# Double-buffered scratch for the squares of the final RMSNorm on the Scalar engine

A Trainium2 kernel in raw Bass, reviewed for correctness before it was run.

## The reference

~~~python
import jax, jax.numpy as jnp
from jax import lax
import numpy as np
D_MODEL = 1024
BATCH = 1
SEQ = 128
DEPTH = 1
DEC_BATCH = 1
DEC_SEQ = 1024
PAST_LEN = 256
GRID_W = 64
A_HEADS = 4
A_HEAD_DIM = 64
A_WIDTH = A_HEADS * A_HEAD_DIM
CHUNK = 128
POOL_WINDOWS = (2, 4, 8, 16)
POOL_GROUP = 64
B_WIDTH = len(POOL_WINDOWS) * POOL_GROUP
C_HEADS = 8
QK_NOPE = 64
QK_ROPE = 32
V_DIM = 64
Q_LORA = 384
KV_LORA = 256
C_WIDTH = C_HEADS * V_DIM
MIX_WIDTH = A_WIDTH + B_WIDTH + C_WIDTH
ROPE_AXIS = QK_ROPE // 2
ROPE_THETA = 10000.0
Q_BLOCK = 128
ATTN_SCALE = (QK_NOPE + QK_ROPE) ** -0.5
OFF_U = 0
OFF_V = OFF_U + A_WIDTH
OFF_P = OFF_V + A_WIDTH
OFF_CQ = OFF_P + B_WIDTH
OFF_CKV = OFF_CQ + Q_LORA
OFF_KR = OFF_CKV + KV_LORA
PROJ_COLS = OFF_KR + QK_ROPE
N_EXPERTS = 16
EXPERT_FF = 1024
EC_CAPACITY = 2
NORM_EPS = 1e-6
kernel_name = "hybrid_diffusion_ec_mla_step"
def rmsnorm(x, g):
    xf = x.astype(jnp.float32)
    y = xf * lax.rsqrt(jnp.mean(xf * xf, axis=-1, keepdims=True) + NORM_EPS)
    return y.astype(x.dtype) * g
def axial_rope_tables(n, dtype):
    rows = n // GRID_W
    row = jnp.repeat(jnp.arange(rows), GRID_W).astype(jnp.float32)
    col = jnp.broadcast_to(jnp.arange(GRID_W), (rows, GRID_W)).reshape(-1).astype(jnp.float32)
    inv = 1.0 / (ROPE_THETA ** (jnp.arange(0, ROPE_AXIS, 2, dtype=jnp.float32) / ROPE_AXIS))
    ang_r = row[:, None] * inv[None, :]
    ang_c = col[:, None] * inv[None, :]
    return (jnp.cos(ang_r).astype(dtype), jnp.sin(ang_r).astype(dtype),
            jnp.cos(ang_c).astype(dtype), jnp.sin(ang_c).astype(dtype))
def rotate(x, cos, sin):
    h = ROPE_AXIS // 2
    x1, x2 = x[..., :h], x[..., h:]
    return jnp.concatenate([x1 * cos - x2 * sin, x1 * sin + x2 * cos], axis=-1)
def axial_rope(x, tabs):
    cos_r, sin_r, cos_c, sin_c = tabs
    return jnp.concatenate([rotate(x[..., :ROPE_AXIS], cos_r, sin_r),
                            rotate(x[..., ROPE_AXIS:], cos_c, sin_c)], axis=-1)
def chunk_mlp(u, v, w_s, b_s):
    b, n, _ = u.shape
    nc = n // CHUNK
    vc = v.reshape(b, nc, CHUNK, A_HEADS, A_HEAD_DIM)
    s = jnp.einsum('hpq,bcqhd->bcphd', w_s, vc) + b_s.T[:, :, None]
    return u * s.reshape(b, n, A_WIDTH)
def multiscale_pool(p, w_pool, pool_scale):
    b, n, _ = p.shape
    pf = p.astype(jnp.float32)
    cs = jnp.concatenate([jnp.zeros((b, 1, B_WIDTH), jnp.float32), jnp.cumsum(pf, axis=1)], axis=1)
    t = jnp.arange(n)
    outs = []
    for g, w in enumerate(POOL_WINDOWS):
        sl = slice(g * POOL_GROUP, (g + 1) * POOL_GROUP)
        left = w // 2
        right = w - 1 - left
        lo = jnp.clip(t - left, 0, n)
        hi = jnp.clip(t + right + 1, 0, n)
        seg = cs[..., sl]
        mean = (seg[:, hi] - seg[:, lo]) / (hi - lo).astype(jnp.float32)[None, :, None]
        diff = (mean - pf[..., sl]).astype(p.dtype)
        outs.append(jnp.einsum('bnc,cd->bnd', diff, w_pool[g]))
    return jnp.concatenate(outs, axis=-1) * pool_scale
def attention(q, k, v):
    b, nq, h, dq = q.shape
    nb = nq // Q_BLOCK
    qb = q.reshape(b, nb, Q_BLOCK, h, dq).transpose(1, 0, 2, 3, 4)
    def block(qi):
        s = jnp.einsum('bqhd,bkhd->bhqk', qi, k).astype(jnp.float32) * ATTN_SCALE
        pr = jax.nn.softmax(s, axis=-1).astype(v.dtype)
        return jnp.einsum('bhqk,bkhd->bqhd', pr, v)
    o = lax.map(block, qb)
    return o.transpose(1, 0, 2, 3, 4).reshape(b, nq, h * v.shape[-1])
def mla_keys_values(ckv, krope, w_kvb_l):
    b, m, _ = ckv.shape
    kv = jnp.einsum('bmr,rf->bmf', ckv, w_kvb_l).reshape(b, m, C_HEADS, QK_NOPE + V_DIM)
    k_nope, v = kv[..., :QK_NOPE], kv[..., QK_NOPE:]
    k = jnp.concatenate([k_nope, jnp.broadcast_to(krope[:, :, None, :], (b, m, C_HEADS, QK_ROPE))], axis=-1)
    return k, v
def ec_ffn(h, w_router, w1, w3, w2):
    b, n, d = h.shape
    cap = EC_CAPACITY * n // N_EXPERTS
    logits = jnp.einsum('bnd,de->bne', h, w_router).astype(jnp.float32)
    aff = jax.nn.softmax(logits, axis=-1).transpose(0, 2, 1)
    gate, idx = lax.top_k(aff, cap)
    xs = jax.vmap(lambda hb, ib: hb[ib])(h, idx)
    hid = jax.nn.silu(jnp.einsum('becd,edf->becf', xs, w1)) * jnp.einsum('becd,edf->becf', xs, w3)
    y = jnp.einsum('becf,efd->becd', hid, w2) * gate[..., None].astype(h.dtype)
    return jax.vmap(lambda ib, yb: jnp.zeros((n, d), yb.dtype).at[ib.reshape(-1)].add(yb.reshape(-1, d)))(idx, y)
def mixing(h, P, l, ctx):
    b, n, _ = h.shape
    proj = jnp.einsum('bnd,df->bnf', h, P['w_in'][l])
    u = jax.nn.gelu(proj[..., OFF_U:OFF_V])
    va = jax.nn.gelu(proj[..., OFF_V:OFF_P])
    pin = proj[..., OFF_P:OFF_CQ]
    c_q = proj[..., OFF_CQ:OFF_CKV]
    c_kv = proj[..., OFF_CKV:OFF_KR]
    k_rope = proj[..., OFF_KR:PROJ_COLS]
    out_a = chunk_mlp(u, va, P['w_s'][l], P['b_s'][l])
    out_b = multiscale_pool(pin, P['w_pool'][l], P['pool_scale'][l])
    q = jnp.einsum('bnr,rf->bnf', rmsnorm(c_q, P['q_norm_g'][l]), P['w_qb'][l])
    q = q.reshape(b, n, C_HEADS, QK_NOPE + QK_ROPE)
    ckv = rmsnorm(c_kv, P['kv_norm_g'][l])
    if ctx is None:
        all_ckv, all_krope = ckv, k_rope
    else:
        ctx_ckv, ctx_krope = ctx
        tabs = axial_rope_tables(n, h.dtype)
        q_tabs = tuple(t[:, None, :] for t in tabs)
        q = jnp.concatenate([q[..., :QK_NOPE], axial_rope(q[..., QK_NOPE:], q_tabs)], axis=-1)
        all_ckv = jnp.concatenate([ctx_ckv, ckv], axis=1)
        all_krope = jnp.concatenate([ctx_krope, axial_rope(k_rope, tabs)], axis=1)
    k, v = mla_keys_values(all_ckv, all_krope, P['w_kvb'][l])
    out_c = attention(q, k, v)
    mixed = jnp.concatenate([out_a, out_b, out_c], axis=-1)
    return jnp.einsum('bnm,md->bnd', mixed, P['w_out'][l]), ckv, k_rope
def trunk_layer(x, cond, P, l, ctx=None):
    mod = jnp.einsum('bd,df->bf', jax.nn.silu(cond), P['w_ada'][l]) + P['b_ada'][l]
    sh1, sc1, g1, sh2, sc2, g2 = jnp.split(mod[:, None, :], 6, axis=-1)
    h = rmsnorm(x, P['norm1_g'][l]) * (1 + sc1) + sh1
    mix, ckv, krope = mixing(h, P, l, ctx)
    x = x + g1 * mix
    h = rmsnorm(x, P['norm2_g'][l]) * (1 + sc2) + sh2
    x = x + g2 * ec_ffn(h, P['w_router'][l], P['w_e1'][l], P['w_e3'][l], P['w_e2'][l])
    return x, ckv, krope
def setup_inputs(seed: int = 0) -> dict:
    key = jax.random.key(seed)
    ks = jax.random.split(key, 26)
    f32 = jnp.float32
    def nrm(k, shape, scale):
        return jax.random.normal(k, shape, f32) * scale
    return {
        "x_prompt": nrm(ks[0], (BATCH, SEQ, D_MODEL), 1.0),
        "x_sample": nrm(ks[1], (DEC_BATCH, DEC_SEQ, D_MODEL), 1.0),
        "cache_ckv": nrm(ks[2], (DEC_BATCH, DEPTH, PAST_LEN, KV_LORA), 1.0),
        "cache_krope": nrm(ks[3], (DEC_BATCH, DEPTH, PAST_LEN, QK_ROPE), 1.0),
        "c": nrm(ks[4], (DEC_BATCH, D_MODEL), 1.0),
        "c_ctx": nrm(ks[5], (D_MODEL,), 1.0),
        "w_ada": nrm(ks[6], (DEPTH, D_MODEL, 6 * D_MODEL), 0.5 * D_MODEL ** -0.5),
        "b_ada": nrm(ks[7], (DEPTH, 6 * D_MODEL), 0.01),
        "norm1_g": 1.0 + nrm(ks[8], (DEPTH, D_MODEL), 0.05),
        "norm2_g": 1.0 + nrm(ks[9], (DEPTH, D_MODEL), 0.05),
        "w_in": nrm(ks[10], (DEPTH, D_MODEL, PROJ_COLS), D_MODEL ** -0.5),
        "w_s": nrm(ks[11], (DEPTH, A_HEADS, CHUNK, CHUNK), CHUNK ** -0.5),
        "b_s": 1.0 + nrm(ks[12], (DEPTH, A_HEADS, CHUNK), 0.1),
        "w_pool": nrm(ks[13], (DEPTH, len(POOL_WINDOWS), POOL_GROUP, POOL_GROUP), POOL_GROUP ** -0.5),
        "pool_scale": 1.0 + nrm(ks[14], (DEPTH, B_WIDTH), 0.1),
        "q_norm_g": 1.0 + nrm(ks[15], (DEPTH, Q_LORA), 0.05),
        "w_qb": nrm(ks[16], (DEPTH, Q_LORA, C_HEADS * (QK_NOPE + QK_ROPE)), Q_LORA ** -0.5),
        "kv_norm_g": 1.0 + nrm(ks[17], (DEPTH, KV_LORA), 0.05),
        "w_kvb": nrm(ks[18], (DEPTH, KV_LORA, C_HEADS * (QK_NOPE + V_DIM)), KV_LORA ** -0.5),
        "w_out": nrm(ks[19], (DEPTH, MIX_WIDTH, D_MODEL), MIX_WIDTH ** -0.5),
        "w_router": nrm(ks[20], (DEPTH, D_MODEL, N_EXPERTS), D_MODEL ** -0.5),
        "w_e1": nrm(ks[21], (DEPTH, N_EXPERTS, D_MODEL, EXPERT_FF), D_MODEL ** -0.5),
        "w_e3": nrm(ks[22], (DEPTH, N_EXPERTS, D_MODEL, EXPERT_FF), D_MODEL ** -0.5),
        "w_e2": nrm(ks[23], (DEPTH, N_EXPERTS, EXPERT_FF, D_MODEL), EXPERT_FF ** -0.5),
        "final_norm_g": 1.0 + nrm(ks[24], (D_MODEL,), 0.05),
    }
def reference(x_prompt, x_sample, cache_ckv, cache_krope, c, c_ctx, w_ada, b_ada, norm1_g, norm2_g,
              w_in, w_s, b_s, w_pool, pool_scale, q_norm_g, w_qb, kv_norm_g, w_kvb, w_out,
              w_router, w_e1, w_e3, w_e2, final_norm_g):
    P = {'w_ada': w_ada, 'b_ada': b_ada, 'norm1_g': norm1_g, 'norm2_g': norm2_g, 'w_in': w_in,
         'w_s': w_s, 'b_s': b_s, 'w_pool': w_pool, 'pool_scale': pool_scale, 'q_norm_g': q_norm_g,
         'w_qb': w_qb, 'kv_norm_g': kv_norm_g, 'w_kvb': w_kvb, 'w_out': w_out, 'w_router': w_router,
         'w_e1': w_e1, 'w_e3': w_e3, 'w_e2': w_e2}
    cond_ctx = c_ctx[None, :]
    xp = x_prompt
    ckvs = []
    kropes = []
    for l in range(DEPTH):
        xp, ckv_l, krope_l = trunk_layer(xp, cond_ctx, P, l)
        ckvs.append(ckv_l)
        kropes.append(krope_l)
    y_prompt = rmsnorm(xp, final_norm_g)
    new_ckv = jnp.stack(ckvs, axis=1)
    new_krope = jnp.stack(kropes, axis=1)
    xs = x_sample
    for l in range(DEPTH):
        xs, _, _ = trunk_layer(xs, c, P, l, ctx=(cache_ckv[:, l], cache_krope[:, l]))
    y_sample = rmsnorm(xs, final_norm_g)
    return (y_prompt, y_sample, new_ckv, new_krope)
_drawn_inputs = setup_inputs
def setup_inputs(seed=0):
    import zlib
    import numpy as np
    out = dict(_drawn_inputs(seed))
    spreads = {}
    factors = {'cache_ckv': 8.0,
     'cache_krope': 8.0,
     'b_ada': 4.416,
     'norm2_g': 5.258,
     'b_s': 4.629,
     'pool_scale': 4.017,
     'q_norm_g': 8.0}
    for name, (base, spread) in spreads.items():
        noise = np.random.default_rng([zlib.crc32(name.encode()), seed]).standard_normal(out[name].shape)
        drawn = base * np.exp(spread * noise) if base else spread * noise
        out[name] = __import__('jax').numpy.asarray(drawn.astype(out[name].dtype))
    for name, factor in factors.items():
        out[name] = (out[name] * factor).astype(out[name].dtype)
    return out
~~~

## The kernel before

This version failed with a data race:

~~~text
RaceCondition: Single-core race (core 0)
WRITE(mreg) without proper synchronization with prior op WRITE(mreg) which is Activation instruction #746, but this WRITE is only synchronized with Activation instructions through #745.
Prior Instruction I-4099 : ACT Activation wait:S[fin_in0]>=16 out=[dt.float32@mreg_set:[[9216, 128], [1, 1024]], dt.float32@stat_set:[[48, 128], [1, 1]]] in=[dt.float32@wreg_set:[[24576, 128], [1, 1024]], 0, 1, 0] func=ActivationFunctionType.Square  update:S[fss_ok]++1
Current Instruction I-4101 : ACT Activation wait:S[fin_in1]>=16 out=[dt.float32@mreg_set:[[9216, 128], [1, 1024]], dt.float32@stat_set+1:[[48, 128], [1, 1]]] in=[dt.float32@wreg_set+1024:[[24576, 128], [1, 1024]], 0, 1, 0] func=ActivationFunctionType.Square  update:S[fss_ok]++1
~~~

Parts that the change does not touch are left out, as marked.

~~~python
from contextlib import ExitStack
import numpy as np
import concourse.bass as bass
from concourse import mybir
ALU = mybir.AluOpType
ACT = mybir.ActivationFunctionType
F32 = mybir.dt.float32
U32 = mybir.dt.uint32
AX_X = mybir.AxisListType.X
P = 128
D = 1024
KD = D // P
NS, NPR = 1024, 128
T = NS + NPR
NT = T // P
GROUPS = [(0, 512), (512, 512), (1024, 128)]
GTILES = [range(0, 4), range(4, 8), range(8, 9)]
PAST = 256
KEYS = NS + PAST
ALLK = KEYS + NPR
HEADS, NOPE, ROPE, VD = 8, 64, 32, 64
QK = NOPE + ROPE
QL, KVL = 384, 256
SCALE = float(QK) ** -0.5
OFF_V, OFF_P, OFF_CQ, OFF_CKV, OFF_KR, COLS = 256, 512, 768, 1152, 1408, 1440
NE, FF = 16, 1024
CAPS, CAPP = 2 * NS // NE, 2 * NPR // NE
CAP = CAPS + CAPP
EPS = 1e-6
PAD = 8
FLAT = NS + NPR + 4 * PAD
FLAT_AT = [PAD, PAD + 512, NS + 3 * PAD]
RING = 6
V_N1, V_N2, V_C, V_PS, V_QN, V_KN, V_ROWS = 0, 8, 16, 32, 34, 37, 39
def tables():
    eye_ones = np.concatenate([np.eye(P), np.ones((P, P))], 1).astype(np.float32)
    inv = np.zeros((P, 2, FLAT), np.float32)
    for g, w in enumerate((2, 4, 8, 16)):
        left, right = w // 2, w - 1 - w // 2
        for n, at in ((NS, FLAT_AT[0]), (NPR, FLAT_AT[2])):
            t = np.arange(n)
            count = np.clip(t + right + 1, 0, n) - np.clip(t - left, 0, n)
            inv[64 * (g % 2):64 * (g % 2) + 64, g // 2, at:at + n] = 1.0 / count.astype(np.float32)
    axis = ROPE // 2
    freq = (1.0 / (10000.0 ** (np.arange(0, axis, 2, dtype=np.float32) / axis))).astype(np.float32)
    tok = np.arange(NS)
    pos = [(tok // 64).astype(np.float32), (tok % 64).astype(np.float32)]
    cos = np.ones((ROPE, T), np.float32)
    sin = np.zeros((ROPE, T), np.float32)
    for r in range(ROPE):
        ang = pos[r // axis] * freq[r % 8]
        cos[r, :NS] = np.cos(ang)
        sin[r, :NS] = np.sin(ang) * (-1.0 if r % axis < 8 else 1.0)
    q_rope = np.concatenate([np.ones((NOPE, T), np.float32), cos, sin])
    k_rope = np.concatenate([sin, sin, cos, cos])
    return {
        "eye_ones": eye_ones,
        "inv_count": inv.reshape(P, 2 * FLAT),
        "q_rope": q_rope,
        "k_rope": k_rope,
    }
def plan_jobs():
    jobs = [("vecs", "D"), ("w_s", "D")]
    jobs += [("h", g, k, "DA"[k % 2]) for g in range(3) for k in range(KD)]
    jobs += [("ada", 0, "D"), ("mod", 0, "D")]
    jobs += [("va", t, "A") for t in range(NT)]
    jobs += [("u", 0, g, "A") for g in range(3)]
    jobs += [("ada", 1, "D"), ("mod", 1, "D")] + [("g1", c, hf, "D") for c in range(2) for hf in range(2)]
    jobs += [("u", 1, g, "A") for g in range(3)]
    jobs += [("ada", 2, "D"), ("mod", 2, "D")]
    jobs += [("pin", m, g, "D") for m in range(2) for g in range(3)]
    latent = [("ckv", m, g, "D") for g in range(3) for m in range(2)]
    latent += [("cq", m, g, "D") for g in range(3) for m in range(3)] + [("kr", 0, "D")]
    for n, job in enumerate(latent):
        jobs.append(job)
        if n and latent[n - 1][:2] in (("ckv", 1), ("cq", 2)):
            jobs.append(("sskv" if latent[n - 1][0] == "ckv" else "ssq", latent[n - 1][2], "D"))
    jobs += [("kr", g, "D") for g in (1, 2)]
    jobs += [("gate", m, g, "D") for m in range(2) for g in range(3)]
    jobs += [("pool", m, g, "A") for m in range(2) for g in range(3)]
    jobs += [("cache_c", "D"), ("cache_r", "D"), ("new", "D")]
    return jobs
def build(nc, x_prompt, x_sample, cache_ckv, cache_krope, c, c_ctx, w_ada, b_ada, norm1_g, norm2_g,
          w_in, w_s, b_s, w_pool, pool_scale, q_norm_g, w_qb, kv_norm_g, w_kvb, w_out, w_router,
          w_e1, w_e3, w_e2, final_norm_g, eye_ones, inv_count, q_rope, k_rope,
          y_prompt, y_sample, new_ckv, new_krope):
    JOBS = plan_jobs()
    NUM = {j[:-1]: n for n, j in enumerate(JOBS)}
    OUT = [sum(j[-1] == JOBS[n][-1] for j in JOBS[:n + 1]) for n in range(len(JOBS))]
    ctx = ExitStack()
    with ctx:
        def sb(name, shape, dt=F32):
            return ctx.enter_context(nc.sbuf_tensor(name, shape, dt))
        def sem(name):
            return ctx.enter_context(nc.semaphore(name))
        ps = ctx.enter_context(nc.psum_tensor("ps", [P, 8, 512], F32))
        bank = [ps[:, b, :] for b in range(8)]
        wreg = sb("wreg", [P, 24576])
        hreg = sb("hreg", [P, 9216])
        mreg = sb("mreg", [P, 9216])
        creg = sb("creg", [P, 2 * ALLK])
        def view(region, at, *dims):
            n = int(np.prod(dims))
            v = region[:, at:at + n]
            if len(dims) == 2:
                return v.rearrange("p (a b) -> p a b", a=dims[0])
            if len(dims) == 3:
                return v.rearrange("p (a b c) -> p a b c", a=dims[0], b=dims[1])
            return v
        w_in_sb = view(wreg, 0, KD, COLS)
        ada_ring = [view(wreg, 11520 + s * 2048, 2048) for s in range(RING)]
        pin = view(wreg, 11520, 2, FLAT)
        win_sum = [view(wreg, 13888 + s * FLAT, FLAT) for s in range(4)]
        cqT = view(wreg, 18624, 3, T)
        q_mul = view(wreg, 22080, T)
        kr_mul = view(wreg, 23232, T)
        qT = view(wreg, 0, 2, T)
        kT = view(wreg, 2304, 2, ALLK)
        v_sb = view(wreg, 5120, 11, P)
        new_out = view(wreg, 6528, KVL + NOPE)
        cache_c = view(wreg, 6848, 2, KVL)
        cache_r = view(wreg, 7360, 2, P)
        w_out_sb = view(wreg, 8192, KD, D)
        x_again = [view(wreg, 16384 + s * D, D) for s in range(2)]
        x2 = [view(wreg, 18432 + s * D, D) for s in range(2)]
        x2n = [view(wreg, 20480 + s * D, D) for s in range(2)]
        w1 = [view(wreg, s * 4096, KD, 512) for s in range(2)]
        w3 = [view(wreg, 8192 + s * 4096, KD, 512) for s in range(2)]
        w2 = [view(wreg, 16384 + s * 4096, 4, D) for s in range(2)]
        x_fin = [view(wreg, t * D, D) for t in range(NT)]
        hT = view(hreg, 0, KD, T)
        prob = [view(hreg, s * KEYS, KEYS) for s in range(2)]
        probT = view(hreg, 2 * KEYS, 4, KEYS)
        wq_raw = view(hreg, 7680, 3, 2 * QK)
        wq = view(hreg, 8256, 3, 2, P)
        h2T = hT
        y_rows = [view(hreg, s * D, D) for s in range(2)]
        y_rows_p = [view(hreg, 2048 + s * D, D) for s in range(2)]
        final_row = view(hreg, 4096, D)
        x_sb = view(mreg, 0, NT, D)
        mixT = view(mreg, 0, KD, T)
        inv_sb = view(mreg, 2304, 2, FLAT)
        sq = view(mreg, 4864, 4, 512)
        va = view(mreg, 6912, NT, 256)
        x_rows = [view(mreg, s * D, D) for s in range(2)]
        x_rows_p = [view(mreg, 2048 + s * D, D) for s in range(2)]
        xsT = [view(mreg, 4096 + s * KD * CAP, KD, CAP) for s in range(2)]
        yT = view(mreg, 6400, KD, CAP)
        hidT = view(mreg, 7552, KD, CAP)
        silu_h = view(mreg, 8704, 2, CAP)
        fin_junk = view(mreg, 0, D)
        b_rows = view(creg, 0, 3, 512)
        ckvT = view(creg, 0, 2, ALLK)
        aff = view(creg, 0, T)
        logit = view(creg, T, NT, NE)
        prob_e = view(creg, T + 144, NT, NE)
        r_stat = view(creg, T + 288, 4, NT)
        top_val = view(creg, T + 324, CAP)
        top_idx_f = view(creg, T + 468, CAP)
        picked = view(creg, T + 612, 4, NE)
        const = sb("const", [P, 2 * P])
        ident, ones = const[:, 0:P], const[:, P:2 * P]
        vecs = sb("vecs", [P, P])
        vT = sb("vT", [P, V_ROWS])
        cond = sb("cond", [P, KD, 32])
        modT = sb("modT", [P, 2, 48])
        gain1 = sb("gain1", [P, 2, KD])
        gain2 = sb("gain2", [P, 2, KD])
        g1_rows = sb("g1_rows", [P, 2, D])
        bs_sb = sb("bs_sb", [P, 2, P])
        wsT = sb("wsT", [P, 4, P])
        share = sb("share", [P, 512])
        ws_raw = share[:].rearrange("p (h q) -> p h q", h=4)
        wkv = share[:].rearrange("p (k c f) -> p k c f", k=2, c=2)
        w_pool_sb = sb("w_pool_sb", [P, 2, P])
        w_r = sb("w_r", [P, KD, NE])
        rt = sb("rt", [P, 2, 512])
        mod_rows = rt[:, 0, :]
        w_rot = sb("w_rot", [P, KD, ROPE])
        stat = sb("stat", [P, 48])
        top_idx = sb("top_idx", [NE, CAP], U32)
        pick_s = sb("pick_s", [P, NE], U32)
        pick_p = sb("pick_p", [P, NE], U32)
        idx_g = [sb(f"idx_g{s}", [P, 1], U32) for s in range(2)]
        idx_gp = [sb(f"idx_gp{s}", [P, 1], U32) for s in range(2)]
        idx_s = sb("idx_s", [P, 1], U32)
        idx_sp = sb("idx_sp", [P, 1], U32)
        ss_x, rs_x, rx = stat[:, 0:9], stat[:, 9:18], stat[:, 18:27]
        a_max, a_neg, a_sum, a_rec = (stat[:, 28 + 4 * s:32 + 4 * s] for s in range(4))
        ss2, rs2 = stat[:, 44:46], stat[:, 46:48]
        x2_dram = nc.dram_tensor("x2_rows", [T, D], F32, kind="Internal").ap()
        xn_dram = nc.dram_tensor("xn_rows", [T, D], F32, kind="Internal").ap()
        def tok_rows(sample, prompt, t):
            return sample[0, t * P:(t + 1) * P, :] if t < NT - 1 else prompt[0]
        const_in, vecs_in, ws_in, bs_in = sem("const_in"), sem("vecs_in"), sem("ws_in"), sem("bs_in")
        brows_in, wpool_in, w_r_in = sem("brows_in"), sem("wpool_in"), sem("w_r_in")
        x_in = [sem(f"x_in{t}") for t in range(NT)]
        ada_in = [sem(f"ada_in{s}") for s in range(RING)]
        w_in_in = [sem(f"w_in_in{s}") for s in range(3)]
        inv_in, rope_in = sem("inv_in"), sem("rope_in")
        mod_h_d, mod_h_a = sem("mod_h_d"), sem("mod_h_a")
        cleared, pool_cleared = sem("cleared"), sem("pool_cleared")
        ada_mm, job_mm = sem("ada_mm"), sem("job_mm")
        out_d, out_a = sem("out_d"), sem("out_a")
        cond_ok, gain_ok = sem("cond_ok"), sem("gain_ok")
        ssx_ok, var_ok, sqrt_ok, rx_ok, xn_ok = (sem(s) for s in ("ssx_ok", "var_ok", "sqrt_ok", "rx_ok", "xn_ok"))
        wrot_ok, sq_ok, nvar_ok, nsqrt_ok = (sem(s) for s in (
            "wrot_ok", "sq_ok", "nvar_ok", "nsqrt_ok"))
        dve_step, raw_used = sem("dve_step"), sem("raw_used")
        pool_step, diff_ok = sem("pool_step"), sem("diff_ok")
        cache_in, new_st = sem("cache_in"), sem("new_st")
        crope_zero = sem("crope_zero")
        w_out_in = sem("w_out_in")
        wq_in, wkv_in, wq_ok = sem("wq_in"), sem("wkv_in"), sem("wq_ok")
        proj_mm, q_out, k_out, v_out = sem("proj_mm"), sem("q_out"), sem("k_out"), sem("v_out")
        s_mm, max_ok, neg_ok, exp_ok, rec_ok, norm_ok = (sem(s) for s in (
            "s_mm", "max_ok", "neg_ok", "exp_ok", "rec_ok", "norm_ok"))
        t_mm, t_out_a, t_out_d, pv_mm, pv_out = (sem(s) for s in ("t_mm", "t_out_a", "t_out_d", "pv_mm", "pv_out"))
        xa_in = [sem(f"xa_in{s}") for s in range(2)]
        x2_st = [sem(f"x2_st{s}") for s in range(2)]
        xn_st = [sem(f"xn_st{s}") for s in range(2)]
        o_mm, o_out, x2_ok, ss2_ok, var2_ok, sqrt2_ok, rec2_ok, x2n_ok = (sem(s) for s in (
            "o_mm", "o_out", "x2_ok", "ss2_ok", "var2_ok", "sqrt2_ok", "rec2_ok", "x2n_ok"))
        h2_mm, h2_out_a, h2_out_d, lg_mm, lg_out = (sem(s) for s in (
            "h2_mm", "h2_out_a", "h2_out_d", "lg_mm", "lg_out"))
        r_mm, r_step, r_exp = sem("r_mm"), sem("r_step"), sem("r_exp")
        w1_in = [sem(f"w1_in{s}") for s in range(2)]
        w3_in = [sem(f"w3_in{s}") for s in range(2)]
        w2_in = [sem(f"w2_in{s}") for s in range(2)]
        idx_ok, sidx_ok = sem("idx_ok"), sem("sidx_ok")
        rows_in = [sem(f"rows_in{s}") for s in range(2)]
        rows_p_in = [sem(f"rows_p_in{s}") for s in range(2)]
        h_mm, silu_ok, hid_ok, y_mm, y_out, tr_mm, tr_out = (sem(s) for s in (
            "h_mm", "silu_ok", "hid_ok", "y_mm", "y_out", "tr_mm", "tr_out"))
        added, added_p = sem("added"), sem("added_p")
        fin_in = [sem(f"fin_in{t}") for t in range(NT)]
        fin_st = sem("fin_st")
        frow_in = sem("frow_in")
        fss_ok, fvar_ok, fsqrt_ok, frec_ok, fin_ok = (sem(s) for s in (
            "fss_ok", "fvar_ok", "fsqrt_ok", "frec_ok", "fin_ok"))
        def evicted(eng, n):
            eng.wait_ge(out_d if JOBS[n][-1] == "D" else out_a, OUT[n])
        def computed(eng, n):
            if JOBS[n][0] == "ada":
                eng.wait_ge(ada_mm, (JOBS[n][1] + 1) * KD)
            else:
                eng.wait_ge(job_mm, sum(j[0] != "ada" for j in JOBS[:n + 1]))
        block = ctx.enter_context(nc.Block())
        @block.sync
        def _(sp):
            sp.dma_start(const[:], eye_ones).then_inc(const_in, 16)
            for row, src, n in ((V_N1, norm1_g[0], 8), (V_N2, norm2_g[0], 8), (V_C, c[0], 8), (V_C + 8, c_ctx, 8),
                                (V_PS, pool_scale[0], 2), (V_QN, q_norm_g[0], 3), (V_KN, kv_norm_g[0], 2)):
                sp.dma_start(vecs[row:row + n, :], src.rearrange("(n p) -> n p", p=P)).then_inc(vecs_in, 16)
            sp.dma_start(ws_raw, w_s[0].rearrange("h p q -> p h q")).then_inc(ws_in, 16)
            for t in range(NT):
                sp.dma_start(x_sb[:, t, :], tok_rows(x_sample, x_prompt, t)).then_inc(x_in[t], 16)
            def ada_chunk(n):
                r, k = divmod(n, KD)
                if n >= RING:
                    sp.wait_ge(ada_mm, n - RING + 1)
                sp.dma_start(ada_ring[n % RING],
                             w_ada[0, k * P:(k + 1) * P, r * 2048:(r + 1) * 2048]).then_inc(ada_in[n % RING], 16)
            for n in range(6):
                ada_chunk(n)
            sp.wait_ge(cleared, 1)
            for r in range(3):
                for g in range(4):
                    at = r * 2048 + g * 512
                    sp.dma_start(b_rows[32 * g:32 * g + 2, r, :],
                                 b_ada[0:1, at:at + 512].to_broadcast([2, 512])).then_inc(brows_in, 16)
            for n in range(6, 8):
                ada_chunk(n)
            for s, (a, z) in enumerate(((OFF_V, OFF_P), (0, OFF_V), (OFF_P, COLS))):
                sp.dma_start(w_in_sb[:, :, a:z],
                             w_in[0, :, a:z].rearrange("(k p) f -> p k f", p=P)).then_inc(w_in_in[s], 16)
# ... lines 277 to 358 left out
            for t in range(NT):
                sp.dma_start(x_fin[t], x2_dram[t * P:(t + 1) * P, :]).then_inc(fin_in[t], 16)
            for t in range(NT):
                sp.wait_ge(fin_ok, t + 1)
                sp.dma_start(tok_rows(y_sample, y_prompt, t), x_fin[t]).then_inc(fin_st, 16)
            sp.wait_ge(fin_st, 16 * NT)
        @block.tensor
# ... lines 366 to 689 left out
        def _(act):
            act.wait_ge(cleared, 1)
            act.wait_ge(out_d, 1)
            for cnd in range(2):
                a = act.activation(cond[:, :, cnd], vT[:, V_C + 8 * cnd:V_C + 8 * cnd + 8], ACT.Silu)
            a.then_inc(cond_ok, 1)
            for t in range(NT):
                act.wait_ge(x_in[t], 16)
                a = act.activation(hreg[:, t * D:(t + 1) * D], x_sb[:, t, :], ACT.Square, accum_out=ss_x[:, t:t + 1])
                if t in (3, 7, 8):
                    a.then_inc(ssx_ok, 1)
            act.wait_ge(var_ok, 1)
            act.activation(rs_x, rs_x, ACT.Sqrt).then_inc(sqrt_ok, 1)
            squares = 0
            for n, job in enumerate(JOBS):
                kind = job[0]
                o = bank[n % 8]
                if kind in ("ckv", "cq"):
                    g0, gn = GROUPS[job[2]]
                    src = ckvT if kind == "ckv" else cqT
                    at = g0 if job[2] < 2 or kind == "cq" else KEYS
                    evicted(act, n)
                    if squares >= 4:
                        m = squares - 4
                        if m in LAST_SQ:
                            computed(act, NUM[LAST_SQ[m]])
                        else:
                            act.wait_ge(raw_used, 1 + sum(x not in LAST_SQ for x in range(m)))
                    act.activation(sq[:, squares % 4, 0:gn], src[:, job[1], at:at + gn], ACT.Square).then_inc(sq_ok, 1)
                    squares += 1
                if kind in ("sskv", "ssq"):
                    gn = GROUPS[job[1]][1]
                    m = job[1] + (3 if kind == "ssq" else 0)
                    act.wait_ge(nvar_ok, m + 1)
                    act.activation(rt[:, m % 2, 0:gn], rt[:, m % 2, 0:gn], ACT.Sqrt).then_inc(nsqrt_ok, 1)
                if job[-1] != "A":
                    continue
                if kind != "va":
                    computed(act, n)
                if kind == "h":
                    g, k = job[1], job[2]
                    g0, gn = GROUPS[g]
                    a = act.activation(hT[:, k, g0:g0 + gn], o[:, 0:gn], ACT.Copy)
                elif kind == "va":
                    if job[1] == 0:
                        act.wait_ge(gain_ok, 1)
                        evicted(act, NUM[("h", 2, KD - 1)])
                        for k in range(1, KD, 2):
                            for cnd, (x, z) in enumerate(((0, NS), (NS, T))):
                                a = act.activation(hT[:, k, x:z], hT[:, k, x:z], ACT.Identity,
                                                   bias=modT[:, cnd, k:k + 1], scale=gain1[:, cnd, k:k + 1])
                        a.then_inc(mod_h_a, 1)
                    computed(act, n)
                    a = act.activation(va[:, job[1], :], o[:, 0:256], ACT.Gelu_apprx_tanh)
                elif kind == "u":
                    g0, gn = GROUPS[job[2]]
                    a = act.activation(mixT[:, job[1], g0:g0 + gn], o[:, 0:gn], ACT.Gelu_apprx_tanh)
                elif kind == "pool":
                    g0, gn = GROUPS[job[2]]
                    a = act.activation(mixT[:, 2 + job[1], g0:g0 + gn], o[:, 0:gn], ACT.Copy,
                                       scale=vT[:, V_PS + job[1]:V_PS + job[1] + 1])
                a.then_inc(out_a, 1)
            with act.Fori(0, 4) as i:
                for g, (k0, kn) in enumerate(((0, 512), (512, 512), (1024, 384))):
                    act.wait_ge(proj_mm, i * 12 + 7 + g)
                    act.activation(kT[0:64, 0, k0:k0 + kn], bank[g][0:64, 0:kn], ACT.Copy)
                    act.activation(kT[0:64, 1, k0:k0 + kn], bank[g][64:128, 0:kn], ACT.Copy).then_inc(k_out, 1)
                def turned(n, ch):
                    t, j = divmod(n, 2)
                    act.wait_ge(t_mm, i * 50 + 3 * n + ch + 1 if n < 16 else i * 50 + 48 + (n - 16) + 1)
                    w = 512 if n < 16 else P
                    act.activation(probT[:, 2 * (t % 2) + j, ch * 512:ch * 512 + w], bank[6][:, 0:w],
                                   ACT.Copy).then_inc(t_out_a, 1)
                units = 2 * NT
                for n in range(units + 1):
                    if n >= 1:
                        turned(n - 1, 0)
                    if n < units:
                        act.wait_ge(neg_ok, i * 18 + n + 1)
                        if n >= 2:
                            act.wait_ge(t_mm, i * 50 + 3 * (n - 1))
                        w = KEYS if n < 16 else NPR
                        s = 3 * (n % 2)
                        src = ps[:, s:s + 3, :].rearrange("p b f -> p (b f)")[:, 0:w]
                        act.activation(prob[n % 2][:, 0:w], src, ACT.Exp, bias=a_neg[:, n % 4:n % 4 + 1], scale=SCALE,
                                       accum_out=a_sum[:, n % 4:n % 4 + 1]).then_inc(exp_ok, 1)
                    if 1 <= n <= 16:
                        turned(n - 1, 1)
            def h2_evict(t):
                act.wait_ge(h2_mm, 2 * t + 1)
                cnd = t // 8
                for a in range(4):
                    ins = act.activation(h2T[:, a, t * P:(t + 1) * P], bank[4][:, a * P:(a + 1) * P], ACT.Identity,
                                         bias=modT[:, cnd, 24 + a:25 + a], scale=gain2[:, cnd, a:a + 1])
                ins.then_inc(h2_out_a, 1)
            act.wait_ge(gain_ok, 2)
            for t in range(NT):
                act.wait_ge(x2_ok, t + 1)
                if t >= 2:
                    act.wait_ge(xn_st[t % 2], 16 * (t // 2))
                    act.wait_ge(h2_mm, 2 * (t - 1))
                act.activation(x2n[t % 2], x2[t % 2], ACT.Square, accum_out=ss2[:, t % 2:t % 2 + 1]).then_inc(ss2_ok, 1)
                act.wait_ge(var2_ok, t + 1)
                act.activation(rs2[:, t % 2:t % 2 + 1], ss2[:, t % 2:t % 2 + 1], ACT.Sqrt).then_inc(sqrt2_ok, 1)
                if t >= 1:
                    h2_evict(t - 1)
            h2_evict(NT - 1)
            act.wait_ge(r_step, R_SHIFT)
            act.activation(prob_e, logit, ACT.Exp).then_inc(r_exp, 1)
            def expert(e, first=False):
                for f in range(8):
                    act.wait_ge(h_mm, e * 16 + 2 * f + 1)
                    if not (first and f < 2):
                        act.wait_ge(hid_ok, e * 8 + f - 1)
                    act.activation(silu_h[:, f % 2, :], bank[f % 2][:, 0:CAP], ACT.Silu).then_inc(silu_ok, 1)
                for dm in range(8):
                    act.wait_ge(y_mm, e * 8 + dm + 1)
                    for cnd, (a, z) in enumerate(((0, CAPS), (CAPS, CAP))):
                        ins = act.activation(yT[:, dm, a:z], bank[4 + dm % 2][:, a:z], ACT.Copy,
                                             scale=modT[:, cnd, 40 + dm:41 + dm])
                    ins.then_inc(y_out, 1)
            expert(0, first=True)
            with act.Fori(1, NE) as e:
                expert(e)
            for t in range(NT + 1):
                if t < NT:
                    act.wait_ge(fin_in[t], 16)
                    act.activation(fin_junk, x_fin[t], ACT.Square, accum_out=ss_x[:, t:t + 1]).then_inc(fss_ok, 1)
                if t > 0:
                    act.wait_ge(fvar_ok, t)
                    act.activation(rs_x[:, t - 1:t], rs_x[:, t - 1:t], ACT.Sqrt).then_inc(fsqrt_ok, 1)
        @block.vector
        def _(dve):
            steps = [0]
            def then(ins):
                steps[0] += 1
                ins.then_inc(dve_step, 1)
                dve.wait_ge(dve_step, steps[0])
            dve.memset(cond[:], 0.0)
            dve.memset(w_pool_sb[:], 0.0)
            dve.memset(b_rows, 0.0).then_inc(cleared, 1)
            normed = 0
            for n, job in enumerate(JOBS):
                kind = job[0]
                o = bank[n % 8]
                if job[-1] != "D":
                    continue
                computed(dve, n)
                if kind == "vecs":
                    dve.tensor_copy(vT[:], o[:, 0:V_ROWS]).then_inc(out_d, 1)
                elif kind == "w_s":
                    dve.tensor_copy(wsT[:].rearrange("p h q -> p (h q)"), o).then_inc(out_d, 1)
                    dve.wait_ge(ssx_ok, 3)
                    dve.tensor_scalar(rs_x, ss_x, 1.0 / D, EPS, ALU.mult, ALU.add).then_inc(var_ok, 1)
                    dve.wait_ge(sqrt_ok, 1)
                    dve.reciprocal(rx, rs_x).then_inc(rx_ok, 1)
                    dve.wait_ge(rx_ok, 1)
                    for t in range(NT):
                        dve.tensor_scalar(x_sb[:, t, :], x_sb[:, t, :], rx[:, t:t + 1], None,
                                          ALU.mult).then_inc(xn_ok, 1)
                elif kind == "ada":
                    r = job[1]
                    if r == 0:
                        dve.wait_ge(brows_in, 16 * 12)
                    dve.tensor_tensor(mod_rows, o, b_rows[:, r, :], ALU.add).then_inc(out_d, 1)
                elif kind == "mod":
                    r = job[1]
                    v = o.rearrange("p (j g c) -> p g j c", j=4, g=4)
                    for cnd in range(2):
                        ins = dve.tensor_copy(modT[:, cnd, 16 * r:16 * r + 16].rearrange("p (g j) -> p g j", g=4),
                                              v[:, :, :, cnd])
                    ins.then_inc(out_d, 1)
                    if r in (0, 2):
                        evicted(dve, n)
                        gain, at, vn = (gain1, 8, V_N1) if r == 0 else (gain2, 32, V_N2)
                        for cnd in range(2):
                            ins = dve.scalar_tensor_tensor(out=gain[:, cnd, :], in0=modT[:, cnd, at:at + 8], scalar=1.0,
                                                           in1=vT[:, vn:vn + 8], op0=ALU.add, op1=ALU.mult)
                        ins.then_inc(gain_ok, 1)
                    if r == 0:
                        dve.wait_ge(gain_ok, 1)
                        evicted(dve, NUM[("h", 2, KD - 2)])
                        for k in range(0, KD, 2):
                            for cnd, (x, z) in enumerate(((0, NS), (NS, T))):
                                ins = dve.tensor_scalar(hT[:, k, x:z], hT[:, k, x:z], gain1[:, cnd, k:k + 1],
                                                        modT[:, cnd, k:k + 1], ALU.mult, ALU.add)
                        ins.then_inc(mod_h_d, 1)
                elif kind == "g1":
                    dve.tensor_copy(g1_rows[:, job[1], job[2] * 512:job[2] * 512 + 512], o).then_inc(out_d, 1)
                elif kind == "h":
                    g, k = job[1], job[2]
                    g0, gn = GROUPS[g]
                    dve.tensor_copy(hT[:, k, g0:g0 + gn], o[:, 0:gn]).then_inc(out_d, 1)
                elif kind == "pin":
                    m, g = job[1], job[2]
                    gn = GROUPS[g][1]
                    if (m, g) == (0, 0):
                        dve.wait_ge(pool_cleared, 1)
                        dve.wait_ge(w_in_in[2], 16)
                        src = w_in_sb[:, :, OFF_KR:COLS].rearrange("p k (b s e) -> p k b s e", b=2, s=2)
                        dst = w_rot[:].rearrange("p k (b s e) -> p k b s e", b=2, s=2)
                        for s in range(2):
                            ins = dve.tensor_copy(dst[:, :, :, s, :], src[:, :, :, 1 - s, :])
                        ins.then_inc(wrot_ok, 1)
                    dve.tensor_copy(pin[:, m, FLAT_AT[g]:FLAT_AT[g] + gn], o[:, 0:gn]).then_inc(out_d, 1)
                elif kind == "ckv":
                    g0, gn = GROUPS[job[2]]
                    at = g0 if job[2] < 2 else KEYS
                    dve.tensor_copy(ckvT[:, job[1], at:at + gn], o[:, 0:gn]).then_inc(out_d, 1)
                elif kind == "cq":
                    g0, gn = GROUPS[job[2]]
                    dve.tensor_copy(cqT[:, job[1], g0:g0 + gn], o[:, 0:gn]).then_inc(out_d, 1)
                elif kind in ("sskv", "ssq"):
                    g = job[1]
                    g0, gn = GROUPS[g]
                    width = KVL if kind == "sskv" else QL
                    evicted(dve, max(x for x in range(n) if JOBS[x][-1] == "D"))
                    r = rt[:, normed % 2, 0:gn]
                    dve.tensor_scalar(r, o[:, 0:gn], 1.0 / width, EPS, ALU.mult, ALU.add).then_inc(nvar_ok, 1)
                    dve.wait_ge(nvar_ok, normed + 1)
                    dve.wait_ge(nsqrt_ok, normed + 1)
                    then(dve.reciprocal(r, r))
                    normed += 1
                    if kind == "sskv":
                        at = g0 if g < 2 else KEYS
                        for m in range(2):
                            ins = dve.scalar_tensor_tensor(out=ckvT[:, m, at:at + gn], in0=ckvT[:, m, at:at + gn],
                                                           scalar=vT[:, V_KN + m:V_KN + m + 1], in1=r,
                                                           op0=ALU.mult, op1=ALU.mult)
                        ins.then_inc(out_d, 1)
                    else:
                        dve.wait_ge(rope_in, 32)
                        dve.tensor_tensor(q_mul[:, g0:g0 + gn], q_mul[:, g0:g0 + gn], r, ALU.mult).then_inc(out_d, 1)
                elif kind == "kr":
                    g0, gn = GROUPS[job[1]]
                    at = g0 if job[1] < 2 else KEYS
                    if job[1] == 0:
                        computed(dve, NUM[("kr", 2)])
                    evicted(dve, n - 1)
                    tmp = rt[64:128, 0, 0:gn]
                    main = rt[64:128, 1, 0:gn]
                    dve.tensor_tensor(tmp, o[0:64, 0:gn], kr_mul[0:64, g0:g0 + gn], ALU.mult)
                    then(dve.tensor_tensor(main, o[64:128, 0:gn], kr_mul[64:128, g0:g0 + gn], ALU.mult))
                    dve.tensor_tensor(kT[64:128, 0, at:at + gn], tmp, main, ALU.add)
                    dve.tensor_tensor(kT[64:128, 1, at:at + gn], tmp, main, ALU.add).then_inc(out_d, 1)
                elif kind == "gate":
                    m, g = job[1], job[2]
                    g0, gn = GROUPS[g]
                    if (m, g) == (0, 0):
                        dve.wait_ge(bs_in, 16 * 4)
                        evicted(dve, NUM[("u", 1, 2)])
                    a = gn // P
                    tmp = sq[:, n % 4, 0:gn]
# ... lines 943 to 954 left out
            with dve.Fori(0, 4) as i:
# ... lines 956 to 975 left out
                def weighed(t):
                    dve.wait_ge(pv_mm, i * NT + t + 1)
                    dve.tensor_copy(mreg[:, bass.ds(i * T + 4 * T + t * P, P)], bank[7][:, 0:P]).then_inc(pv_out, 1)
                for n in range(units):
                    w = KEYS if n < 16 else NPR
# ... lines 981 to 1109 left out
            for t in range(NT + 1):
                if t < NT:
                    dve.wait_ge(fss_ok, t + 1)
                    dve.tensor_scalar(rs_x[:, t:t + 1], ss_x[:, t:t + 1], 1.0 / D, EPS, ALU.mult,
                                      ALU.add).then_inc(fvar_ok, 1)
                if t > 0:
                    dve.wait_ge(fsqrt_ok, t)
                    dve.reciprocal(rx[:, t - 1:t], rs_x[:, t - 1:t]).then_inc(frec_ok, 1)
                    dve.wait_ge(frec_ok, t)
                    dve.scalar_tensor_tensor(out=x_fin[t - 1], in0=x_fin[t - 1], scalar=rx[:, t - 1:t], in1=final_row,
                                             op0=ALU.mult, op1=ALU.mult).then_inc(fin_ok, 1)
        @block.gpsimd
# ... lines 1122 to 1181 left out
R_SHIFT, R_PROB = 3, 6
R_TOP = R_PROB + 1 + 2 * (CAP // 8) + 2
R_PICK = R_TOP + 1
LAST_SQ = {2 * g + 1: ("sskv", g) for g in range(3)} | {6 + 3 * g + 2: ("ssq", g) for g in range(3)}
_INS = ['x_prompt', 'x_sample', 'cache_ckv', 'cache_krope', 'c', 'c_ctx', 'w_ada', 'b_ada', 'norm1_g', 'norm2_g',
        'w_in', 'w_s', 'b_s', 'w_pool', 'pool_scale', 'q_norm_g', 'w_qb', 'kv_norm_g', 'w_kvb', 'w_out', 'w_router',
        'w_e1', 'w_e3', 'w_e2', 'final_norm_g']
_OUTS = [(1, NPR, D), (1, NS, D), (1, 1, NPR, KVL), (1, 1, NPR, ROPE)]
def kernel(**inputs):
# ... lines 1191 to 1194 left out
    for name, a in [(n, inputs[n]) for n in _INS] + list(tables().items()):
        a = np.ascontiguousarray(a)
        arrays[f"in_{name}_dram"] = a
        args.append(nc.dram_tensor(f"in_{name}_dram", a.shape, mybir.dt.from_np(a.dtype), kind="ExternalInput").ap())
    for i, shape in enumerate(_OUTS):
        args.append(nc.dram_tensor(f"out_{i}_dram", shape, F32, kind="ExternalOutput").ap())
# ... lines 1201 to 1204 left out
~~~

## The change

The final RMSNorm needs the sum of squares of each of the nine 128-token tiles. It gets them from Scalar `Square` activations whose elementwise result is discarded and whose `accum_out` is kept. The change gives that discarded result two alternating 1024-column buffers in `mreg`. From the third tile on, the engine also waits on its own `fss_ok` count before it writes a buffer again, so that every reuse is ordered behind the earlier write.

~~~diff
--- before.py
+++ after.py
@@ -147,9 +147,9 @@
         xsT = [view(mreg, 4096 + s * KD * CAP, KD, CAP) for s in range(2)]
         yT = view(mreg, 6400, KD, CAP)
         hidT = view(mreg, 7552, KD, CAP)
         silu_h = view(mreg, 8704, 2, CAP)
-        fin_junk = view(mreg, 0, D)
+        fin_squares = [view(mreg, s * D, D) for s in range(2)]
         b_rows = view(creg, 0, 3, 512)
         ckvT = view(creg, 0, 2, ALLK)
         aff = view(creg, 0, T)
         logit = view(creg, T, NT, NE)
@@ -813,9 +813,11 @@
                 expert(e)
             for t in range(NT + 1):
                 if t < NT:
                     act.wait_ge(fin_in[t], 16)
-                    act.activation(fin_junk, x_fin[t], ACT.Square, accum_out=ss_x[:, t:t + 1]).then_inc(fss_ok, 1)
+                    if t >= 2:
+                        act.wait_ge(fss_ok, t - 1)
+                    act.activation(fin_squares[t % 2], x_fin[t], ACT.Square, accum_out=ss_x[:, t:t + 1]).then_inc(fss_ok, 1)
                 if t > 0:
                     act.wait_ge(fvar_ok, t)
                     act.activation(rs_x[:, t - 1:t], rs_x[:, t - 1:t], ACT.Sqrt).then_inc(fsqrt_ok, 1)
         @block.vector
~~~

## The check

The check is the build for the chip, then a run in the instruction-level simulator with its race detector on. The run must end, and the outputs must be finite and agree with the reference within bounds. The ways it can end:

A. it passes
B. a data race: two accesses to the same memory (SBUF, PSUM or DRAM) that nothing orders, a PSUM bank conflict among them
C. a semaphore race: a wait that different increments can meet, or an increment or clear that is not ordered with a wait and can change what the wait sees
D. deadlock or hang: instructions wait on each other for ever, whether the build finds the cycle, the simulator stops, or the run times out
E. NaN or inf turns up in an output or on the way
F. wrong values: finite, but they differ from the reference by more than the check allows
G. a read of memory that was never written or still holds another tile's data, or an access out of bounds
H. the build refuses the kernel: no space, an operand or instruction that the hardware rules do not allow, or a check of the builder such as low-precision accumulation
I. the chip stops the program with an error

## The review, before the run

**The reported race.** Squares 0 and 1 both wrote `mreg[0:1024]` with no completed wait between them. `fin_squares = [view(mreg, s * D, D) for s in range(2)]` puts even tiles at columns 0..1023 and odd tiles at 1024..2047, so squares 0 and 1 no longer overlap.

**Reuse over all nine trips.** Square t overwrites the buffer of square t-2. `act.wait_ge(fss_ok, t - 1)` needs t-1 increments, which are squares 0..t-2. At t=2 it waits for 1 (square 0). At t=8 it waits for 7 (square 6).

Only these squares increment `fss_ok`, all from one in-order engine, so no other increment can meet the wait. The order also follows without the new wait. In trip t-1 the Scalar engine waits `fvar_ok >= t-1`, and Vector produced that increment after `dve.wait_ge(fss_ok, t + 1)` in its own trip t-2.

**The newly used columns 1024..2047.** These are `x_rows[1]`, the gathered expert rows, and earlier part of `mixT`. The gather code and the TensorE code are not shown. Any transposes of expert 15's rows must precede its up-projections and its `y_mm` increments on TensorE. Scalar waits for `y_mm` up to 15*8+8 = 128 before the tail. Square 0 already wrote `x_rows[0]` under the same chain with no report. `x_rows_p` starts at 2048 and `xsT` at 4096, so neither is touched.

**Deadlock.** Scalar runs Sq0, then Sq1, then waits `fvar_ok` 1, which Vector's trip 0 gives after `fss_ok` 1. Each later trip has the same form. Vector's trip 8 supplies `fvar_ok` 9 before it waits `fsqrt_ok` 8. Scalar's trip 9 then gives `fsqrt_ok` 9. The new wait counts only squares issued earlier on the same engine, so it adds no cycle.

**Statistics columns.**
- `ss_x[:, t:t+1]` is written by Scalar and read by Vector behind `fss_ok >= t+1`.
- `rs_x` goes Vector to Scalar through `fvar_ok`, and back through `fsqrt_ok`.
- `rx` is guarded by `dve.wait_ge(frec_ok, t)` before its use as a pointer scalar. The VectorE page of the Trainium skill says such a same-engine read needs a semaphore.
- Neighbouring columns are disjoint. The opening squares write `ss_x` columns back to back in the same way and got through.
- `accum_out` onto old `ss_x` contents is safe. The opening squares use the same form on never-written columns, so it must overwrite.

**`x_fin`.** Each tile has its own `fin_in[t]`. Scalar waits 16 and reads, and Vector scales in place only after that square's `fss_ok`. SP stores after `fin_ok >= t+1`. Stores share `fin_st`, but the only wait is for the total, 16*9 = 144.

**Build.** Shapes match at [128, 1024] fp32, and no SBUF is added. `fin_junk` has no remaining visible use. Several waits before one activation already occur elsewhere.

**Numerics.** The norm is sum/1024 + eps, square root, reciprocal, then times `final_row`; this matches the reference. The rope tables give the prompt cosine 1 and sine 0. The slices of `modT` used for shift, gain and g2 agree with the six-way split. Tanh GELU is the reference default.

**Least trusted place.** This is the use of `final_row` at `hreg[4096:5120]`. Its load, and Vector's wait on `frow_in`, lie in omitted lines. The failing run need not have reached the first `scalar_tensor_tensor` that reads it. A missing wait there would be a new race. The second doubt is that the earlier run stopped before any output comparison, so a fault in routing or scatter in the omitted parts could still appear as wrong values. Nothing visible points to either.

Chances: A 0.74, B 0.09, C 0.01, D 0.02, E 0.02, F 0.09, G 0.01, H 0.01, I 0.01.

Forecast: A

## The result

The version passed the check.

## Why

**What failed before.** The report sets I-4099 against I-4101. They are the squares of tiles 0 and 1: one waits `S[fin_in0]>=16` and writes column 0 of the statistics, the other waits `S[fin_in1]>=16` and writes column 1. Both wrote `mreg_set:[[9216, 128], [1, 1024]]`. Nothing made the second wait for the first, since the Scalar engine's own program order did not count. The later run passes, and the diff holds only a second scratch buffer and one wait.

**Neighbouring squares.** `fin_squares = [view(mreg, s * D, D) for s in range(2)]` gives columns 0..1023 and 1024..2047. Squares t and t-1 always take different buffers, so the reported pair no longer shares a byte. The one-buffer form was exposed on every pair: before square 2 the engine's only wait in the tail that depended on a square was for `fvar_ok` 1, which proves square 0 finished and says nothing of square 1.

**Reuse of a buffer.** Square t overwrites what square t-2 wrote. `act.wait_ge(fss_ok, t - 1)` asks for t-1 increments, and in the printed lines only the squares increment `fss_ok`. At t=2 the wait is 1 and at t=8 it is 7, so squares 0..t-2 are complete.

A second path gives the same order. In trip t-1 the Scalar engine waits `fvar_ok` for t-1. Vector gave that increment in its trip t-2, behind `dve.wait_ge(fss_ok, t + 1)`, which is t-1 increments there. By this count two buffers alone would be ordered; that form was not run.

**No hang.** The new wait counts only squares already issued on the same engine. Waiting for t would also end, but would hold each square behind the previous one. Waiting for t+1 would ask for the square's own increment and never end. Neither was run.

**The newly used columns.** Columns 1024..2047 are also `x_rows[1]`. The visible order is that Scalar has waited `y_mm` up to 128 in the last expert before the tail starts. TensorE must have read the gathered rows before those matmuls, and its lines are left out. The pass shows the detector found no conflict there. A second buffer at `hreg` 4096 would have taken the bytes of `final_row`.

**Values.** The elementwise squares are never read. Only `accum_out=ss_x[:, t:t + 1]` matters, and each tile has its own column. Vector reads it behind `fss_ok`, the square root sits between `fvar_ok` and `fsqrt_ok`, and the reciprocal is waited for through `frec_ok` before it serves as a scalar. Vector scales `x_fin[t - 1]` in place only after that tile's square has finished reading.

**Not settled.** The pass does not say whether the explicit wait is needed beside the `fvar_ok` path. Nor does it show which lines order the load of `final_row` with its use; it shows only that the detector reported nothing in this run and that the outputs agree with the reference within the bounds.

## On a chip

No run on a chip is shown. The Trainium skill's ScalarE page reports that table-evaluated `Sqrt` is inexact on trn2 (up to 58 ULP measured over [1, 2)) and advises measuring it; nothing shown says whether the simulator reproduces those tables, so the norms' margin on a chip is open.

## The review in hindsight

The forecast was right. The deciding step was the count under "Reuse over all nine trips": square t meets square t-2, the wait needs t-1 increments, and only squares supply them. Noticing the second path through `fvar_ok` closed the question twice, and the cycle check showed that the new wait refers only to earlier work on its own engine.

One argument was weaker than it read: "Square 0 already wrote `x_rows[0]` under the same chain with no report." That run speaks only for columns 0..1023. In it square 1 also wrote columns 0..1023, so no square had yet touched `x_rows[1]`. With two slots, the other slot may have a later last reader. The `y_mm` argument beside it had to carry the point, and it leaned on TensorE lines that are left out.

The place named as least trusted, the load of `final_row`, held in the run.

## What to carry to other kernels

An output that nobody reads is still a write: the race detector here refused two consecutive activations of one engine into the same scratch, so program order on the engine was not enough. When scratch that compute instructions off TensorE write is split into N buffers, check trip t against trip t-N: a wait or an explicit drain ahead of the write must show that earlier write, and any read of it, as complete, and a wait must never count the instruction it guards. Then list the earlier users of the bytes the added buffer takes, because a clean run with the first buffer says nothing about the second.
